# A change to a kernel

A Trainium2 kernel in Tile. Each change is traced through the code before it is run; then its result is given, and at the end why.

## The inputs

From the reference program:

~~~python
D_MODEL = 1024
BATCH = 1
SEQ = 1024
DEPTH = 1
GRID_W = 64
CTX_LEN = 256
N_MIXERS = 3
NORM_EPS = 1e-6
MOD_CHUNKS = 6
SHORT_CONV_WIDTH = 4
SHORT_CONV_PAD = (2, 1)
LRU_WIDTH = 1280
LRU_BLOCKS = 10
LRU_BLOCK = LRU_WIDTH // LRU_BLOCKS
RG_C = 8.0
HGRN_HEAD_DIM = 128
HGRN_HEADS = D_MODEL // HGRN_HEAD_DIM
HGRN_CHUNK = 32
SSD_INNER = 2 * D_MODEL
SSD_HEAD_DIM = 64
SSD_HEADS = SSD_INNER // SSD_HEAD_DIM
SSD_GROUPS = 8
SSD_HPG = SSD_HEADS // SSD_GROUPS
SSD_STATE = 128
SSD_BC = SSD_GROUPS * SSD_STATE
SSD_CONV_DIM = SSD_INNER + 2 * SSD_BC
SSD_CHUNK = 64
FFN_HIDDEN = 2816
FFN_CONV = 3
kernel_name = 'hybrid_rglru_hgrn2_ssd_convffn_dit'
~~~

The reference program's inputs, by name, type and shape:

~~~text
x: float32 [1, 1024, 1024]
c: float32 [1, 1024]
ctx: float32 [1, 256, 1024]
c_ctx: float32 [1024]
mod_w: float32 [1, 1024, 6144]
mod_b: float32 [1, 6144]
ffn_w_up: float32 [1, 1024, 5632]
ffn_conv_w: float32 [1, 3, 3, 5632]
ffn_conv_b: float32 [1, 5632]
ffn_w_down: float32 [1, 2816, 1024]
lru_w_in: float32 [1, 1024, 2560]
lru_conv_w: float32 [1, 4, 1280]
lru_conv_b: float32 [1, 1280]
lru_gate_w: float32 [1, 2, 2, 10, 128, 128]
lru_gate_b: float32 [1, 2, 2, 10, 128]
lru_lambda: float32 [1, 2, 1280]
lru_w_out: float32 [1, 1280, 1024]
hgrn_lb_logits: float32 [1, 2, 1024]
hgrn_w_in: float32 [0, 1024, 5120]
hgrn_norm_w: float32 [0, 128]
hgrn_w_out: float32 [0, 1024, 1024]
ssd_w_in: float32 [0, 1024, 6208]
ssd_conv_w: float32 [0, 4, 4096]
ssd_conv_b: float32 [0, 4096]
ssd_dt_bias: float32 [0, 2, 32]
ssd_a_log: float32 [0, 2, 32]
ssd_d: float32 [0, 32]
ssd_norm_w: float32 [0, 2048]
ssd_w_out: float32 [0, 2048, 1024]
final_norm_w: float32 [1024]
~~~

## The kernel

This version passes the check below.

~~~python
from contextlib import ExitStack
import numpy as np
import concourse.bacc as bacc
import concourse.bass as bass
import concourse.tile as tile
from concourse import mybir
from concourse.masks import make_identity
from concourse._compat import with_exitstack
F32 = mybir.dt.float32
F32R = mybir.dt.float32r
AF = mybir.ActivationFunctionType
ALU = mybir.AluOpType
ENG = mybir.EngineType
PSUM = bass.MemoryType.PSUM
NOSYNC = mybir.DependencyInfo(mybir.DependencyClass.NoSync, mybir.DependencyReason.DATA)
P = 128
D = 1024
KD = D // P
CTX = 256
LAT = 1024
NTOK = CTX + LAT
LRU = 1280
NCH = LRU // P
FH = 2816
NF = FH // P
EPS = 1e-6
GW = 64
ROWS = LAT // GW
CHUNKS = ((0, 512), (512, 512), (1024, 256))
ON_PE = {(0, 0), (1, 0)} | {(k, 1) for k in (0, 1, 2, 4, 6)}
REP = 16
AHEAD_PE = 2
AHEAD_DVE = 2
YLAG = 4
LO_DVE = {6, 7}
XSPLIT = ((0, 512), (512, 1024), (1024, NTOK))
XLO_POOL = {1}
HS_POOL = 8
GROUPS = tuple((j, j + 1) for j in range(0, NF, 2))
DOWN_LAST = {40: 3, 41: 1, 42: 2, 43: 3}
ON_ACT = {(9, 0), (9, 1)}
GL_POOL = set(range(2, 20))
SPLIT = 704
C_CW = 0
C_CB = C_CW + 4 * NCH
C_GB = C_CB + NCH
C_LAM = C_GB + 4 * NCH
C_FW = C_LAM + 2 * NCH
C_FB = C_FW + 9 * 2 * NF
C_MB = C_FB + 2 * NF
C_C = C_MB + 6 * KD
NPAR = C_C + 2 * KD
@with_exitstack
def tile_kernel(ctx: ExitStack, tc: tile.TileContext, x, cx, par, mod_b, mod1, mod2, wyx, gw, w_out, w_up, w_down, fw, out):
    nc = tc.nc
    V, S, G, T = nc.vector, nc.scalar, nc.gpsimd, nc.tensor
    act = S.activation
    load = nc.sync.dma_start
    last = [None]
    def ordered(ins):
        if last[0] is not None:
            tc.add_manual_dep(ins.ins, last[0], NOSYNC, reason="table sets")
        last[0] = ins.ins.name
        return ins
    def pool(name, bufs=1, side=None, **kw):
        return tc.alloc_tile_pool(name=name, bufs=bufs, side=side, reuse_waits="tile", **kw)
    def lo_part(eng, lo, src, hi):
        eng.tensor_tensor(lo, src, hi.bitcast(F32), op=ALU.subtract)
    def mm(o, w, r, start, stop):
        T.matmul(o, w, r, start=start, stop=stop)
    const = ctx.enter_context(tc.tile_pool(name="const", bufs=1))
    ident = const.tile([P, P], F32, name="ident")
    make_identity(nc, ident)
    ones = const.tile([P, P], F32, name="ones")
    V.memset(ones, 1.0)
    pr = const.tile([P, NPAR], F32, name="pr")
    load(pr, par)
    silu_c = const.tile([P, KD, 2], F32, name="silu_c")
    V.tensor_scalar(pr[:, C_MB + KD:C_MB + 2 * KD], pr[:, C_MB + KD:C_MB + 2 * KD], 1.0, None, op0=ALU.add)
    md1 = const.tile([P, KD, 2, 2], F32, name="md1")
    eps = const.tile([P, 1], F32, name="eps")
    V.memset(eps, EPS)
    stat = const.tile([P, 4, 26], F32, name="stat")
    def newton(rs, sd, nv, between=lambda: None):
        V.reciprocal(rs, sd)
        between()
        if rs.shape[1] == 1:
            V.scalar_tensor_tensor(sd, rs, rs, nv, op0=ALU.mult, op1=ALU.mult)
        else:
            V.tensor_tensor(sd, rs, rs, op=ALU.mult)
            V.tensor_tensor(sd, sd, nv, op=ALU.mult)
        V.scalar_tensor_tensor(rs, sd, 1.5, rs, op0=ALU.add, op1=ALU.mult)
    def rstd_of(n, srcs, junks, between=lambda: None):
        m = len(srcs)
        ss, nv, sd, rs = (stat[:, i, n:n + m] for i in range(4))
        for i, (src, junk) in enumerate(zip(srcs, junks)):
            act(junk, src, AF.Square, accum_out=ss[:, i:i + 1])
        ordered(act(sd, ss, AF.Sqrt, bias=eps, scale=1.0 / D))
        V.tensor_scalar(nv, ss, -0.5 / D, -0.5 * EPS, op0=ALU.mult, op1=ALU.add)
        newton(rs, sd, nv, between)
        return [rs[:, i:i + 1] for i in range(m)]
    dr = ctx.enter_context(tc.tile_pool(name="dr", bufs=1, space=bass.MemoryType.DRAM))
    gp = pool("gp", side="right")
    g1 = gp.tile([P, D], F32, name="g1")
    g2 = gp.tile([P, D], F32, name="g2")
    rp = pool("rp", side="right")
    sh2 = rp.tile([P, D], F32, name="sh2")
    sc2 = rp.tile([P, D], F32, name="sc2")
    hp = pool("h", side="right")
    hh = [hp.tile([P, NTOK], F32R, name=f"hh{k}") for k in range(KD)]
    hl = [hp.tile([P, NTOK], F32R, name=f"hl{k}") for k in range(KD)]
    wp = pool("w")
    ps_x = pool("ps_x", side="right", space=PSUM)
    ps_b = pool("ps_b", bufs=5, space=PSUM)
    def bank():
        return ps_b.tile([P, 512], F32, tag="pb", name="pb")
    def split(raw, lo_eng):
        wh = wp.tile([P, KD, P], F32R, tag="wh", name="wh", bufs=3)
        wl = wp.tile([P, KD, P], F32R, tag="wl", name="wl", bufs=3)
        S.copy(wh, raw)
        lo_part(lo_eng, wl, raw, wh)
        return wh, wl
    def load_weight(n):
        raw = wp.tile([P, KD, P], F32, tag="raw", name="raw", bufs=2)
        load(raw, wyx[n].rearrange("p (k m) -> p k m", k=KD))
        return raw
    def weight(n, lo_eng):
        return split(load_weight(n), lo_eng)
    def k_step_late(outs, spans, w, k):
        wh, wl = w
        for i, (ws, hs) in enumerate(((wh, hh), (wl, hh), (wh, hl))):
            for o, (a, n) in zip(outs, spans):
                mm(o, ws[:, k], hs[k][:, a:a + n], k == 0 and i == 0, k == KD - 1 and i == 2)
    def k_step(outs, spans, w, k):
        wh, wl = w
        for o, (a, n) in zip(outs, spans):
            mm(o, wh[:, k], hh[k][:, a:a + n], k == 0, False)
            mm(o, wh[:, k], hl[k][:, a:a + n], False, False)
        for o, (a, n) in zip(outs, spans):
            mm(o, wl[:, k], hh[k][:, a:a + n], False, k == KD - 1)
    YS = ((CTX, 512), (CTX + 512, 512))
    def x_outs():
        xp = ps_x.tile([P, 1536], F32, tag="xp", name="xp")
        return xp, [xp[:, a:a + n] for a, n in CHUNKS]
    p0 = pool("p0")
    xT = p0.tile([P, KD, NTOK], F32, name="xT")
    def head_load(src):
        t = p0.tile([P, D], F32, tag="ld", name="ld", bufs=8)
        load(t, src)
        return t
    def x_load(i):
        return head_load(cx[i * P:(i + 1) * P] if i < 2 else x[(i - 2) * P:(i - 1) * P])
    def mod_load(k):
        return [head_load(mod1[k, :, s * D:(s + 1) * D]) for s in range(2)]
    def mod_b1(k, s):
        return pr[:, C_MB + s * KD + k:C_MB + s * KD + k + 1]
    def mod_pe(k):
        for s in range(2):
            if (k, s) in ON_PE:
                i = 2 * k + s
                pm = pm_all[:, 2 * REP * i:2 * REP * (i + 1)]
                for kk in range(KD):
                    mm(pm.rearrange("p (r v) -> p r v", v=2), mr[k][s][:, kk * P:(kk + 1) * P], silu_c[:, kk].unsqueeze(1).to_broadcast([P, REP, 2]), kk == 0, kk == KD - 1)
                pms[k, s] = pm
    def mod_dve(k):
        for s in range(2):
            if (k, s) not in ON_PE:
                for v, row in enumerate((sh2, sc2)):
                    V.scalar_tensor_tensor(hl[KD - 1][:, :D], mr[k][s], 1.0, row, op0=ALU.mult, op1=ALU.mult, accum_out=md1[:, k, s, v:v + 1])
                V.tensor_scalar(md1[:, k, s], md1[:, k, s], mod_b1(k, s), None, op0=ALU.add)
    def modulate(k):
        for s in range(2):
            if (k, s) in ON_PE:
                act(md1[:, k, s], pms.pop((k, s))[:, :2], AF.Identity, bias=mod_b1(k, s))
        hf = xT[:, k]
        for v, t in ((1, slice(0, CTX)), (0, slice(CTX, NTOK))):
            act(hf[:, t], hf[:, t], AF.Identity, bias=md1[:, k, 0, v:v + 1], scale=md1[:, k, 1, v:v + 1])
        last[0] = S.copy(hh[k], hf).ins.name
        lo_part(V if k in LO_DVE else G, hl[k], hf, hh[k])
    def evac(p):
        for j, pts in zip((2 * p, 2 * p + 1), tps.pop(p)):
            for q, pt in enumerate(pts):
                o, pv = xT[:, 4 * q:4 * q + 4, j * P:(j + 1) * P], pt.rearrange("p (a b) -> p a b", a=4)
                (V.tensor_copy if j % 2 or q else S.copy)(o, pv)
                yield
    mr, pms, tps = {}, {}, {}
    def mod_start(k):
        mod_dve(k)
        mod_pe(k)
    with tc.manual_schedule(engines={ENG.PE, ENG.DVE, ENG.Activation}):
        act(silu_c, pr[:, C_C:].rearrange("p (t k) -> p k t", t=2), AF.Silu)
        act(stat[:, 0, :1], eps, AF.Sqrt)
        xts = [x_load(j) for j in range(4)]
        bp, _ = x_outs()
        bcs = [bp[:, :512], bp[:, 512:1024], bp[:, 1024:], bank()]
        for i, pb in enumerate(bcs):
            v, q = divmod(i, 2)
            for k in range(4):
                dg = xT[:, i, k * P:(k + 1) * P]
                V.tensor_scalar(dg, ident, silu_c[:, 4 * q + k, v:v + 1], None, op0=ALU.mult)
                mm(pb[:, k * P:(k + 1) * P], ones, dg, True, True)
        pm_all = bank()
        for p in range(5):
            js = (2 * p, 2 * p + 1)
            ev = evac(p - 1) if p else iter(())
            rss = rstd_of(2 * p, xts[2 * p:2 * p + 2], [(hh[j] if j < KD else hl[j - KD])[:, :D] for j in js], lambda: next(ev, None))
            tps[p] = []
            for a in range(2):
                if (p, a) == (4, 0):
                    mod_pe(0)
                xt = xts[2 * p + a]
                if a:
                    G.tensor_tensor(xt, xt, rss[a].to_broadcast([P, D]), op=ALU.mult)
                else:
                    V.tensor_scalar(xt, xt, rss[a], None, op0=ALU.mult)
                pts = [bank(), bank()]
                for k in range(KD):
                    T.transpose(pts[k // 4][:, k % 4 * P:(k % 4 + 1) * P], xt[:, k * P:(k + 1) * P], ident)
                tps[p].append(pts)
                next(ev, None)
            for _ in ev:
                pass
            if p == 1:
                for i, pb in enumerate(bcs):
                    (S.copy if i < 2 else V.tensor_copy)((sh2, sc2)[i // 2][:, i % 2 * 512:i % 2 * 512 + 512], pb)
            if p < 3:
                xts += [x_load(2 * p + j) for j in (4, 5)]
            if p == 2:
                w_x = load_weight(NCH)
            if p >= 2:
                mr[p - 2] = mod_load(p - 2)
        w_y = load_weight(0)
        mr.update((k, mod_load(k)) for k in range(3, KD))
        for _ in evac(4):
            pass
        n_pe, n_dve = 1, 0
        w_x = split(w_x, G)
        def mods_to(a, b):
            nonlocal n_pe, n_dve
            while n_dve < min(a, KD):
                mod_dve(n_dve)
                n_dve += 1
            while n_pe < min(b, KD):
                mod_pe(n_pe)
                n_pe += 1
        mods_to(1, 1)
        modulate(0)
        mods_to(1 + AHEAD_DVE, 2)
        xp, xo0 = x_outs()
        y0 = [bank(), bank()]
        for k in range(KD + YLAG):
            if k == 0:
                w_y = split(w_y, G)
            if k + 1 < KD:
                modulate(k + 1)
            mods_to(k + 2 + AHEAD_DVE, k + 2 + AHEAD_PE)
            if k < KD:
                k_step_late(xo0, CHUNKS, w_x, k)
            if k >= YLAG:
                k_step(y0, YS, w_y, k - YLAG)
    NL = 2 * NCH
    lam = pr[:, C_LAM:C_LAM + NL]
    sp = const.tile([P, 6, NL], F32, name="sp")
    ordered(act(sp[:, 0], lam, AF.Abs))
    ordered(act(sp[:, 0], sp[:, 0], AF.Exp, scale=-1.0))
    V.tensor_scalar(sp[:, 1], sp[:, 0], 2.0, None, op0=ALU.add)
    V.reciprocal(sp[:, 1], sp[:, 1])
    V.tensor_tensor(sp[:, 1], sp[:, 1], sp[:, 0], op=ALU.mult)
    V.tensor_tensor(sp[:, 2], sp[:, 1], sp[:, 1], op=ALU.mult)
    V.memset(sp[:, 3], 1.0 / 19.0)
    for n in (17, 15, 13, 11, 9, 7, 5, 3, 1):
        V.tensor_tensor(sp[:, 3], sp[:, 3], sp[:, 2], op=ALU.mult)
        V.tensor_scalar(sp[:, 3], sp[:, 3], 1.0 / n, None, op0=ALU.add)
    V.scalar_tensor_tensor(sp[:, 3], sp[:, 3], 2.0, sp[:, 1], op0=ALU.mult, op1=ALU.mult)
    V.tensor_scalar(sp[:, 0], lam, -1.0, 0.0, op0=ALU.mult, op1=ALU.max)
    V.tensor_tensor(sp[:, 3], sp[:, 3], sp[:, 0], op=ALU.add)
    V.tensor_scalar(sp[:, 4], sp[:, 3], -8.0, None, op0=ALU.mult)
    V.tensor_scalar(sp[:, 5], sp[:, 3], 4.0, None, op0=ALU.mult)
    p0.release()
    gwp = pool("gwp")
    wk = pool("wk")
    mp = pool("mp")
    def mod_part(cols):
        acc = mp.tile([P, 512], F32, tag="macc", name="macc", bufs=2)
        G.memset(acc, 0.0)
        load(acc[0:1], mod_b[:, cols + 2 * D:cols + 2 * D + 512])
        for kk in range(KD):
            r = mp.tile([P, 512], F32, tag="mraw", name="mraw", bufs=3)
            load(r, mod2[kk * P:(kk + 1) * P, cols:cols + 512])
            V.scalar_tensor_tensor(acc, r, silu_c[:, kk, 0:1], acc, op0=ALU.mult, op1=ALU.add)
        return acc
    def mod_row(dst, cols, add):
        acc = mod_part(cols)
        pb = bank()
        mm(pb, ones, acc, True, True)
        V.tensor_scalar(dst[:, cols % D:cols % D + 512], pb, add, None, op0=ALU.add)
    mods = [lambda n=n, c=c: mod_row((g1, sh2, sc2, g2)[n], n * D + c, float(n == 2)) for n in range(4) for c in (0, 512)]
    rgd = dr.tile([NCH - 2, P, LAT], F32, name="rgd")
    rgd2 = [dr.tile([P, LAT], F32, name=f"rgd{t}") for t in (NCH - 2, NCH - 1)]
    def gate_weight(t):
        raw = wp.tile([P, 4, P], F32, tag="raw", name="raw", bufs=2)
        load(raw, gw[t].rearrange("p (k m) -> p k m", k=4))
        wh = gwp.tile([P, 4, P], F32R, tag="gh", name="gwh")
        wl = gwp.tile([P, 4, P], F32R, tag="gl", name="gwl")
        S.copy(wh, raw)
        lo_part(G, wl, raw, wh)
        return wh, wl
    def y_done(yb):
        gy = wk.tile([P, LAT], F32, tag="gy", name="gy", bufs=2)
        for q in range(2):
            ordered(act(gy[:, q * 512:(q + 1) * 512], yb[q], AF.Gelu_apprx_tanh))
        return gy
    def y_mm(w):
        yb = [bank(), bank()]
        for q in range(2):
            for k in range(KD):
                k_step(yb[q:q + 1], YS[q:q + 1], w, k)
        return yb
    def conv(t, xp):
        cw = [pr[:, C_CW + t * 4 + i:C_CW + t * 4 + i + 1] for i in range(4)]
        cb = pr[:, C_CB + t:C_CB + t + 1]
        xc = wk.tile([P, NTOK], F32, tag="xc", name="xc")
        act(xc, xp[:, :NTOK], AF.Identity, bias=cb, scale=cw[2])
        for tap in (0, 1, 3):
            s = tap - 2
            for a, b in ((0, CTX), (CTX, NTOK)):
                oa, ob = max(a, a - s), min(b, b - s)
                V.scalar_tensor_tensor(xc[:, oa:ob], xp[:, oa + s:ob + s], cw[tap], xc[:, oa:ob], op0=ALU.mult, op1=ALU.add)
        xh = wk.tile([P, NTOK], F32R, tag="xh", name="xh")
        xl = wk.tile([P, NTOK], F32R, tag="xl", name="xl")
        for i, (a, b) in enumerate(XSPLIT):
            S.copy(xh[:, a:b], xc[:, a:b])
            lo_part(G if i in XLO_POOL else V, xl[:, a:b], xc[:, a:b], xh[:, a:b])
        return xc, xh, xl
    sigs = []
    def gates(t, xc, xh, xl, wh, wl):
        sigs.clear()
        r_t, i_t = {}, {}
        for d in range(2):
            for g in range(2):
                j = 2 * d + g
                gb = pr[:, C_GB + j * NCH + t:C_GB + j * NCH + t + 1]
                dst = wk.tile([P, NTOK], F32, tag="rb"[g], name="rb"[g], bufs=2)
                (r_t, i_t)[g][d] = dst
                bs = [bank() for _ in CHUNKS]
                for b, (a, n) in zip(bs, CHUNKS):
                    mm(b[:, :n], wh[:, j], xh[:, a:a + n], True, False)
                    mm(b[:, :n], wh[:, j], xl[:, a:a + n], False, False)
                    mm(b[:, :n], wl[:, j], xh[:, a:a + n], False, True)
                for b, (a, n) in zip(bs, CHUNKS):
                    o = dst[:, a:a + n] if g == 0 else b[:, :n]
                    sigs.append(ordered(act(o, b[:, :n], AF.Sigmoid, bias=gb)).ins.name)
                    if g:
                        V.tensor_tensor(dst[:, a:a + n], b[:, :n], xc[:, a:a + n], op=ALU.mult)
        return r_t, i_t
    def recur(t, r_t, i_t, gy):
        a_t = {}
        for d in range(2):
            c = d * NCH + t
            a_t[d] = wk.tile([P, NTOK], F32, tag="a", name="a", bufs=2)
            ordered(act(a_t[d], r_t[d], AF.Exp, scale=sp[:, 4, c:c + 1]))
            ordered(act(r_t[d], r_t[d], AF.Tanh, scale=sp[:, 5, c:c + 1]))
        for d in range(2):
            ordered(act(r_t[d], r_t[d], AF.Sqrt))
            V.scalar_tensor_tensor(r_t[d], a_t[d], 1.0, r_t[d], op0=ALU.add, op1=ALU.mult)
            V.tensor_tensor(i_t[d], i_t[d], r_t[d], op=ALU.mult)
            at, bt = a_t[d], i_t[d]
            if d == 0:
                V.tensor_tensor_scan(at, at, bt, 0.0, op0=ALU.mult, op1=ALU.add)
            else:
                V.tensor_tensor_scan(at[:, CTX - 1::-1], at[:, CTX - 1::-1], bt[:, CTX - 1::-1], 0.0, op0=ALU.mult, op1=ALU.add)
                V.tensor_tensor_scan(at[:, NTOK - 1:CTX - 1:-1], at[:, NTOK - 1:CTX - 1:-1], bt[:, NTOK - 1:CTX - 1:-1], at[:, 0:1], op0=ALU.mult, op1=ALU.add)
        hs = wk.tile([P, LAT], F32, tag="hs", name="hs", bufs=2)
        V.tensor_tensor(hs, a_t[0][:, CTX:], a_t[1][:, CTX:], op=ALU.add)
        (G if t < HS_POOL else V).tensor_tensor(hs, hs, gy, op=ALU.mult)
        load(rgd[t] if t < NCH - 2 else rgd2[t - NCH + 2], hs)
        return hs
    wpairs = {}
    def wo_pair(pl, c, m, after=None, lo=G):
        raw = wp.tile([P, 2, 512], F32, tag="raw", name="wor", bufs=2)
        load(raw, w_out[2 * m * P:(2 * m + 2) * P, c * 512:(c + 1) * 512].rearrange("(k p) n -> p k n", p=P))
        wh = pl.tile([P, 2, 512], F32R, tag="wh", name="woh", bufs=3)
        wl = pl.tile([P, 2, 512], F32R, tag="wl", name="wol", bufs=3)
        ins = S.copy(wh, raw)
        if after:
            tc.add_manual_dep(ins.ins, after, NOSYNC, reason="keep the gates first")
        lo_part(lo, wl, raw, wh)
        wpairs[c, m] = wh, wl
    def rg_part(i, c, hi):
        pl = op0 if c == 0 and i % 4 >= 2 else op
        gh = pl.tile([P, NCH, P], F32R, tag="rgh", name="rgh", bufs=2)
        gl = pl.tile([P, NCH, P], F32R, tag="rgl", name="rgl", bufs=2)
        raw = pl.tile([P, NCH - 2, P], F32, tag="rgr", name="rgr")
        cols = slice(i * P, (i + 1) * P)
        load(raw, rgd[:, :, cols].rearrange("t p n -> p t n"))
        hi(gh[:, :NCH - 2], raw)
        lo_part(V, gl[:, :NCH - 2], raw, gh[:, :NCH - 2])
        m = 1 + c
        r2 = op.tile([P, 2, P], F32, tag="rg2", name="rg2", bufs=2)
        for j in range(m):
            load(r2[:, j], rgd2[j][:, cols])
        S.copy(gh[:, NCH - 2:NCH - 2 + m], r2[:, :m])
        lo_part(V, gl[:, NCH - 2:NCH - 2 + m], r2[:, :m], gh[:, NCH - 2:NCH - 2 + m])
        return gh, gl
    wg = gate_weight(0)
    wx = weight(NCH + 1, G)
    xs = conv(0, xp)
    gy = y_done(y0)
    wy = weight(1, G)
    for t in range(NCH):
        r_t, i_t = gates(t, *xs, *wg)
        if t < NCH - 1:
            wg = gate_weight(t + 1)
            xp, xo = x_outs()
            for k in range(KD):
                k_step(xo, CHUNKS, wx, k)
            if t < NCH - 2:
                wx = weight(NCH + t + 2, G)
            xs = conv(t + 1, xp)
            recur(t, r_t, i_t, gy)
            yb = y_mm(wy)
            if t < NCH - 2:
                wy = weight(t + 2, G)
            gy = y_done(yb)
            if t == NCH - 2:
                for m in range(2):
                    wo_pair(wp, 0, m)
        else:
            mp.release()
            hp.release()
            op = pool("op", side="right")
            op0 = pool("op0", side="right")
            rg_first = [rg_part(0, 0, V.tensor_copy)]
            for m in range(2, 5):
                wo_pair(op, 0, m, sigs[3 * m - 2])
            hs = recur(t, r_t, i_t, gy)
            rg_first += [rg_part(i, 0, V.tensor_copy) for i in range(1, 4)]
        if 0 < t <= len(mods):
            mods[t - 1]()
    ps_x.release()
    r9h = op0.tile([P, LAT], F32R, name="r9h")
    r9l = op0.tile([P, LAT], F32R, name="r9l")
    S.copy(r9h, hs)
    lo_part(V, r9l, hs, r9h)
    wo_pair(wp, 1, 0)
    wk.release()
    gwp.release()
    x1p = pool("x1")
    x1 = [x1p.tile([P, D], F32, name=f"x1_{i}") for i in range(KD)]
    def weight_up(n):
        raw = wp.tile([P, KD, P], F32, tag="raw", name="raw", bufs=2)
        load(raw, w_up[n].rearrange("p (k m) -> p k m", k=KD))
        return split(raw, G)
    tiles = [n for j in range(NF) for n in (j, NF + j)]
    wu = {}
    us = {}
    def up_psum(pos):
        return (ps_u2 if pos % 3 == 2 else ps_u).tile([P, LAT], F32, tag="u", name="u")
    def up_k(pos, u, q, k):
        wh, wl = wu[tiles[pos]]
        o, s = u[:, q * 512:(q + 1) * 512], slice(q * 512, (q + 1) * 512)
        mm(o, wh[:, k], h2h[:, k, s], k == 0, False)
        mm(o, wh[:, k], h2l[:, k, s], False, False)
        mm(o, wl[:, k], h2h[:, k, s], False, k == KD - 1)
    for c in range(2):
        cs = slice(c * 512, (c + 1) * 512)
        if c:
            op0.release()
            ps_b.release()
            ps_d = pool("ps_d", bufs=2, space=PSUM)
            ps_u = pool("ps_u", bufs=2, space=PSUM)
            ps_t = pool("ps_t", bufs=2, side="right", space=PSUM)
            h2p = pool("h2")
            h2h = h2p.tile([P, KD, LAT], F32R, name="h2h")
            h2l = h2p.tile([P, KD, LAT], F32R, name="h2l")
        for i in range(KD):
            if c == 0:
                load(x1[i], x[i * P:(i + 1) * P])
            rgs = rg_first[i] if c == 0 and i < 4 else rg_part(i, c, S.copy)
            pb = ps_d.tile([P, 512], F32, tag="pd", name="pd") if c else bank()
            for k in range(NCH):
                wh, wl = wpairs[c, k // 2]
                if c == 0 and k == NCH - 1:
                    gh, gl = (r[:, i * P:(i + 1) * P] for r in (r9h, r9l))
                else:
                    gh, gl = (r[:, k] for r in rgs)
                mm(pb, gh, wh[:, k % 2], k == 0, False)
                mm(pb, gl, wh[:, k % 2], False, False)
                mm(pb, gh, wl[:, k % 2], False, k == NCH - 1)
            V.tensor_tensor(pb, pb, g1[:, cs], op=ALU.mult)
            V.tensor_tensor(x1[i][:, cs], pb, x1[i][:, cs], op=ALU.add)
            if c == 0:
                continue
            if i == KD - 1:
                wu[tiles[1]] = weight_up(tiles[1])
                for p in range(2):
                    us[p] = up_psum(p)
                    for k in range(KD):
                        up_k(p, us[p], 0, k)
            xn = op.tile([P, D], F32, tag="xn", name="xn", bufs=2)
            rs, = rstd_of(10 + i, [x1[i]], [xn])
            V.scalar_tensor_tensor(xn, x1[i], rs, sc2, op0=ALU.mult, op1=ALU.mult)
            V.tensor_tensor(xn, xn, sh2, op=ALU.add)
            for q in range(2):
                pt = ps_t.tile([P, 512], F32, tag="pt", name="pt")
                for j in range(4):
                    k = 4 * q + j
                    T.transpose(pt[:, j * P:(j + 1) * P], xn[:, k * P:(k + 1) * P], ident)
                pv = pt.rearrange("p (k n) -> p k n", k=4)
                oh, ol = (t[:, 4 * q:4 * q + 4, i * P:(i + 1) * P] for t in (h2h, h2l))
                S.copy(oh, pv)
                lo_part(V, ol, pv, oh)
        if c == 0:
            for m in range(1, 5):
                wo_pair(wp if m == 1 else op, 1, m, None, V)
            wu[tiles[0]] = weight_up(tiles[0])
    for p in range(2):
        for k in range(KD):
            up_k(p, us[p], 1, k)
    op.release()
    rp.release()
    ps_t.release()
    ps_u2 = pool("ps_u2", side="right", space=PSUM)
    fp = pool("fp", side="right")
    TAPS = [(dy, dx) for dy in (-1, 0, 1) for dx in (-1, 0, 1) if (dy, dx) != (0, 0)]
    def conv2d(pos):
        n = tiles[pos]
        u = us.pop(pos)
        acc = fp.tile([P, LAT], F32, tag="acc", name="acc", bufs=3)
        def w(dy, dx):
            c = C_FW + (3 * (dy + 1) + dx + 1) * 2 * NF + n
            return pr[:, c:c + 1]
        act(acc, u, AF.Identity, bias=pr[:, C_FB + n:C_FB + n + 1], scale=w(0, 0))
        uv = u.rearrange("p (a b) -> p a b", b=GW)
        av = acc.rearrange("p (a b) -> p a b", b=GW)
        for dy, dx in TAPS:
            r0, r1 = max(0, -dy), ROWS - max(0, dy)
            c0, c1 = max(0, -dx), GW - max(0, dx)
            o = av[:, r0:r1, c0:c1]
            V.scalar_tensor_tensor(o, uv[:, r0 + dy:r1 + dy, c0 + dx:c1 + dx], w(dy, dx), o, op0=ALU.mult, op1=ALU.add)
        return acc
    gs, ws = {}, {}
    def down_weight(j, c):
        pl, n, tags = (fp, 512, ("dr", "dh", "dl")) if c is not None else (wp, D, ("raw", "wh", "wl"))
        cs = slice(c * 512, (c + 1) * 512) if c is not None else slice(0, D)
        raw, wh, wl = (pl.tile([P, n], dt, tag=tag, name=tag, bufs=nb)
                       for tag, dt, nb in zip(tags, (F32, F32R, F32R), (2, 4, 4) if c is not None else (2, 3, 3)))
        load(raw, w_down[j * P:(j + 1) * P, cs])
        G.tensor_tensor(raw, raw, g2[:, cs], op=ALU.mult)
        S.copy(wh, raw)
        lo_part(G, wl, raw, wh)
        for q in range(2) if c is None else (c,):
            o = q * 512 if c is None else 0
            ws[j, q] = wh[:, o:o + 512], wl[:, o:o + 512]
    def down(group, i, c, idle_act=False):
        pd = ps_d.tile([P, 512], F32, tag="pd", name="pd")
        ts = slice(i * P, (i + 1) * P)
        for m, j in enumerate(group):
            (wh, wl), (gh, gl) = ws[j, c], gs[j]
            mm(pd, gh[:, ts], wh, m == 0, False)
            mm(pd, gl[:, ts], wh, False, False)
            mm(pd, gh[:, ts], wl, False, m == len(group) - 1)
        xs = x1[i][:, c * 512:(c + 1) * 512]
        if idle_act:
            t = fp.tile([P, 512], F32, tag="dr", name="dt", bufs=2)
            S.copy(t, pd)
            G.tensor_tensor(xs, t, xs, op=ALU.add)
        else:
            V.tensor_tensor(xs, pd, xs, op=ALU.add)
    def prepare(g, c):
        return lambda: [down_weight(j, c) for j in GROUPS[g]]
    NG = len(GROUPS)
    todo = [(0, prepare(0, 0)), (0, prepare(0, 1))]
    for g in range(NG - 1):
        for c in range(2):
            todo += [(1, lambda g=g, i=i, c=c: down(GROUPS[g], i, c, (g, c) in ON_ACT)) for i in range(KD)]
            if g + 1 < NG - 1:
                todo.append((0, prepare(g + 1, c)))
    todo.reverse()
    def down_step(n):
        while n and todo:
            is_product, f = todo.pop()
            f()
            n -= is_product
    for pos in range(len(tiles)):
        n_down = 0 if pos < 5 else DOWN_LAST.get(pos, 4)
        if pos == 4:
            down_step(0)
        if pos > 1:
            us[pos] = up_psum(pos)
            for q in range(2):
                for k in range(KD):
                    up_k(pos, us[pos], q, k)
                    if k % 4 == 3 and n_down:
                        down_step(1)
                        n_down -= 1
        wu.pop(tiles[pos])
        if pos + 2 < len(tiles):
            wu[tiles[pos + 2]] = weight_up(tiles[pos + 2])
        else:
            down_weight(GROUPS[-1][pos + 2 - len(tiles)], None)
        acc = conv2d(pos)
        if pos % 2 == 0:
            aa = acc
        else:
            ordered(act(aa, aa, AF.Silu))
            V.tensor_tensor(aa, aa, acc, op=ALU.mult)
            gh = fp.tile([P, LAT], F32R, tag="gh", name="gh", bufs=4)
            gl = fp.tile([P, LAT], F32R, tag="gl", name="gl", bufs=4)
            S.copy(gh, aa)
            lo_part(G if pos // 2 in GL_POOL else V, gl, aa, gh)
            gs[pos // 2] = gh, gl
    down_step(len(todo))
    fwb = g1
    load(fwb, fw.to_broadcast([P, D]))
    for i in range(KD):
        o = fp.tile([P, D], F32, tag="acc", name="o", bufs=3)
        ss, nv, sd, rs = (stat[:, j, 18 + i:19 + i] for j in range(4))
        for c, part in enumerate((ss, sd)):
            cs = slice(c * 512, (c + 1) * 512)
            down(GROUPS[-1], i, c)
            act(o[:, cs], x1[i][:, cs], AF.Square, accum_out=part)
            if (i, c) != (KD - 1, 1):
                G.tensor_tensor(x1[i][:, cs], x1[i][:, cs], fwb[:, cs], op=ALU.mult)
            if c == 0:
                V.tensor_scalar(nv, ss, -0.5 / D, -0.5 * EPS, op0=ALU.mult, op1=ALU.add)
                V.tensor_scalar(ss, ss, 1.0 / D, EPS, op0=ALU.mult, op1=ALU.add)
        ordered(act(rs, sd, AF.Sqrt, bias=ss, scale=1.0 / D))
        V.scalar_tensor_tensor(nv, sd, -0.5 / D, nv, op0=ALU.mult, op1=ALU.add)
        newton(sd, rs, nv)
        rs = sd
        rows = out[i * P:(i + 1) * P]
        if i < KD - 1:
            V.tensor_scalar(o[:, :SPLIT], x1[i][:, :SPLIT], rs, None, op0=ALU.mult)
            S.mul(o[:, SPLIT:], x1[i][:, SPLIT:], rs)
            load(rows, o)
        else:
            S.mul(o[:, :512], x1[i][:, :512], rs)
            S.dma_start(rows[:, :512], o[:, :512])
            V.scalar_tensor_tensor(o[:, 512:], x1[i][:, 512:], rs, fwb[:, 512:], op0=ALU.mult, op1=ALU.mult)
            load(rows[:, 512:], o[:, 512:])
    for pl in (fp, gp, h2p, x1p, wp):
        pl.release()
    for pl in (ps_u2, ps_u, ps_d):
        pl.release()
def kernel(*, x, c, ctx, c_ctx, mod_w, mod_b, ffn_w_up, ffn_conv_w, ffn_conv_b, ffn_w_down, lru_w_in, lru_conv_w,
           lru_conv_b, lru_gate_w, lru_gate_b, lru_lambda, lru_w_out, final_norm_w, **unused):
    def cols(a):
        return np.asarray(a).reshape(-1, P).T
    def tiles(w):
        n = w.shape[1] // P
        return np.ascontiguousarray(w.reshape(KD, P, n, P).transpose(2, 1, 0, 3).reshape(n, P, KD * P))
    from concourse.bass_utils import run_bass_kernel_spmd
    arr = np.asarray
    mod_w = arr(mod_w)[0]
    par = np.concatenate([
        cols(arr(lru_conv_w)[0].reshape(4, NCH, P).transpose(1, 0, 2)),
        cols(lru_conv_b), cols(lru_gate_b), cols(lru_lambda), cols(ffn_conv_w), cols(ffn_conv_b), cols(mod_b),
        cols(c), cols(c_ctx)], axis=1)
    assert par.shape == (P, NPAR)
    mod1 = np.empty((KD, P, 2, D), np.float32)
    for k in range(KD):
        for s in range(2):
            w = mod_w[:, s * D + k * P:s * D + (k + 1) * P]
            mod1[k, :, s] = w.reshape(KD, P, P).transpose(1, 0, 2).reshape(P, D) if (k, s) in ON_PE else w.T
    gate = arr(lru_gate_w)[0].reshape(4, NCH, P, P).transpose(1, 2, 0, 3).reshape(NCH, P, 4 * P)
    ins = {
        "x": arr(x)[0], "cx": arr(ctx)[0], "par": par, "mod_b": arr(mod_b),
        "mod1": mod1.reshape(KD, P, 2 * D), "mod2": mod_w[:, 2 * D:],
        "wyx": tiles(arr(lru_w_in)[0]), "gw": gate, "w_out": arr(lru_w_out)[0], "w_up": tiles(arr(ffn_w_up)[0]),
        "w_down": arr(ffn_w_down)[0], "fw": arr(final_norm_w).reshape(1, D),
    }
    ins = {k: np.ascontiguousarray(v) for k, v in ins.items()}
    nc = bacc.Bacc("TRN2", target_bir_lowering=False, num_devices=1)
    aps = {k: nc.dram_tensor(f"{k}_dram", v.shape, mybir.dt.from_np(v.dtype), kind="ExternalInput").ap() for k, v in ins.items()}
    out = nc.dram_tensor("out_0_dram", (LAT, D), F32, kind="ExternalOutput").ap()
    with tile.TileContext(nc) as tc:
        tile_kernel(tc, *[aps[k] for k in ins], out)
    nc.finalize()
    r = run_bass_kernel_spmd(nc, [{f"{k}_dram": v for k, v in ins.items()}], core_ids=[0])
    return r.results[0]["out_0_dram"].reshape(1, LAT, D)
~~~

## The check

Each version is built for the chip and then run in the instruction-level simulator with its race detector on. The run must end, and the outputs must be finite and agree with the reference within bounds. A version can fail by a data race, a semaphore race, a deadlock, NaN or inf, wrong values, a read of memory that it has not written, or a refusal by the build. The simulator fills memory that was never written with NaN and refuses most reads of bytes that still belong to an earlier tile. Tile gives a tile its slot at its first write; tiles of one tag take their slots in the order in which the code first writes them, while other ready work may be reordered; a deadlock over slots is found when the kernel is built. The race detector takes semaphore waits and drains, with what follows from them, as order. Queue order serves between TensorE's matmuls and transposes, except in the row-tile case below; on another engine it does not order a compute instruction's write after an earlier compute instruction's read, whatever the distance. It also counts as data races, when nothing orders them, two engines on one PSUM bank and 32-partition quadrant, reads included; two matmuls from different row tiles of one tiling mode into one bank and quadrant; and two Pool instructions in which different Q7 cores both read or both write the same 16 partitions, the cores being counted from each operand's start partition. A wait on an engine's compute instruction covers its earlier compute instructions. Most reads of SBUF or PSUM bytes last written under another tensor's name are refused, padding included.

## Change 1, to the kernel above

~~~diff
--- before.py
+++ after.py
@@ -258,24 +258,6 @@
                 k_step_late(xo0, CHUNKS, w_x, k)
             if k >= YLAG:
                 k_step(y0, YS, w_y, k - YLAG)
-    NL = 2 * NCH
-    lam = pr[:, C_LAM:C_LAM + NL]
-    sp = const.tile([P, 6, NL], F32, name="sp")
-    ordered(act(sp[:, 0], lam, AF.Abs))
-    ordered(act(sp[:, 0], sp[:, 0], AF.Exp, scale=-1.0))
-    V.tensor_scalar(sp[:, 1], sp[:, 0], 2.0, None, op0=ALU.add)
-    V.reciprocal(sp[:, 1], sp[:, 1])
-    V.tensor_tensor(sp[:, 1], sp[:, 1], sp[:, 0], op=ALU.mult)
-    V.tensor_tensor(sp[:, 2], sp[:, 1], sp[:, 1], op=ALU.mult)
-    V.memset(sp[:, 3], 1.0 / 19.0)
-    for n in (17, 15, 13, 11, 9, 7, 5, 3, 1):
-        V.tensor_tensor(sp[:, 3], sp[:, 3], sp[:, 2], op=ALU.mult)
-        V.tensor_scalar(sp[:, 3], sp[:, 3], 1.0 / n, None, op0=ALU.add)
-    V.scalar_tensor_tensor(sp[:, 3], sp[:, 3], 2.0, sp[:, 1], op0=ALU.mult, op1=ALU.mult)
-    V.tensor_scalar(sp[:, 0], lam, -1.0, 0.0, op0=ALU.mult, op1=ALU.max)
-    V.tensor_tensor(sp[:, 3], sp[:, 3], sp[:, 0], op=ALU.add)
-    V.tensor_scalar(sp[:, 4], sp[:, 3], -8.0, None, op0=ALU.mult)
-    V.tensor_scalar(sp[:, 5], sp[:, 3], 4.0, None, op0=ALU.mult)
     p0.release()
     gwp = pool("gwp")
     wk = pool("wk")
@@ -289,12 +271,14 @@
             load(r, mod2[kk * P:(kk + 1) * P, cols:cols + 512])
             V.scalar_tensor_tensor(acc, r, silu_c[:, kk, 0:1], acc, op0=ALU.mult, op1=ALU.add)
         return acc
-    def mod_row(dst, cols, add):
-        acc = mod_part(cols)
+    def mod_sum(acc):
         pb = bank()
         mm(pb, ones, acc, True, True)
-        V.tensor_scalar(dst[:, cols % D:cols % D + 512], pb, add, None, op0=ALU.add)
-    mods = [lambda n=n, c=c: mod_row((g1, sh2, sc2, g2)[n], n * D + c, float(n == 2)) for n in range(4) for c in (0, 512)]
+        return pb
+    def mod_done(n, c, pb):
+        dst = (g1, sh2, sc2, g2)[n]
+        V.tensor_scalar(dst[:, c:c + 512], pb, float(n == 2), None, op0=ALU.add)
+    mods = [(n, c) for n in range(4) for c in (0, 512)]
     rgd = dr.tile([NCH - 2, P, LAT], F32, name="rgd")
     rgd2 = [dr.tile([P, LAT], F32, name=f"rgd{t}") for t in (NCH - 2, NCH - 1)]
     def gate_weight(t):
@@ -310,22 +294,20 @@
         for q in range(2):
             ordered(act(gy[:, q * 512:(q + 1) * 512], yb[q], AF.Gelu_apprx_tanh))
         return gy
-    def y_mm(w):
-        yb = [bank(), bank()]
-        for q in range(2):
-            for k in range(KD):
-                k_step(yb[q:q + 1], YS[q:q + 1], w, k)
-        return yb
-    def conv(t, xp):
-        cw = [pr[:, C_CW + t * 4 + i:C_CW + t * 4 + i + 1] for i in range(4)]
-        cb = pr[:, C_CB + t:C_CB + t + 1]
+    def y_half(yb, q, w):
+        for k in range(KD):
+            k_step(yb[q:q + 1], YS[q:q + 1], w, k)
+    def conv_centre(t, xp):
         xc = wk.tile([P, NTOK], F32, tag="xc", name="xc")
-        act(xc, xp[:, :NTOK], AF.Identity, bias=cb, scale=cw[2])
+        act(xc, xp[:, :NTOK], AF.Identity, bias=pr[:, C_CB + t:C_CB + t + 1], scale=pr[:, C_CW + t * 4 + 2:C_CW + t * 4 + 3])
+        return xc
+    def conv_taps(t, xp, xc):
         for tap in (0, 1, 3):
             s = tap - 2
             for a, b in ((0, CTX), (CTX, NTOK)):
                 oa, ob = max(a, a - s), min(b, b - s)
-                V.scalar_tensor_tensor(xc[:, oa:ob], xp[:, oa + s:ob + s], cw[tap], xc[:, oa:ob], op0=ALU.mult, op1=ALU.add)
+                V.scalar_tensor_tensor(xc[:, oa:ob], xp[:, oa + s:ob + s], pr[:, C_CW + t * 4 + tap:C_CW + t * 4 + tap + 1], xc[:, oa:ob], op0=ALU.mult, op1=ALU.add)
+    def conv_split(xc):
         xh = wk.tile([P, NTOK], F32R, tag="xh", name="xh")
         xl = wk.tile([P, NTOK], F32R, tag="xl", name="xl")
         for i, (a, b) in enumerate(XSPLIT):
@@ -333,48 +315,48 @@
             lo_part(G if i in XLO_POOL else V, xl[:, a:b], xc[:, a:b], xh[:, a:b])
         return xc, xh, xl
     sigs = []
-    def gates(t, xc, xh, xl, wh, wl):
-        sigs.clear()
-        r_t, i_t = {}, {}
-        for d in range(2):
-            for g in range(2):
-                j = 2 * d + g
-                gb = pr[:, C_GB + j * NCH + t:C_GB + j * NCH + t + 1]
-                dst = wk.tile([P, NTOK], F32, tag="rb"[g], name="rb"[g], bufs=2)
-                (r_t, i_t)[g][d] = dst
-                bs = [bank() for _ in CHUNKS]
-                for b, (a, n) in zip(bs, CHUNKS):
-                    mm(b[:, :n], wh[:, j], xh[:, a:a + n], True, False)
-                    mm(b[:, :n], wh[:, j], xl[:, a:a + n], False, False)
-                    mm(b[:, :n], wl[:, j], xh[:, a:a + n], False, True)
-                for b, (a, n) in zip(bs, CHUNKS):
-                    o = dst[:, a:a + n] if g == 0 else b[:, :n]
-                    sigs.append(ordered(act(o, b[:, :n], AF.Sigmoid, bias=gb)).ins.name)
-                    if g:
-                        V.tensor_tensor(dst[:, a:a + n], b[:, :n], xc[:, a:a + n], op=ALU.mult)
-        return r_t, i_t
-    def recur(t, r_t, i_t, gy):
-        a_t = {}
-        for d in range(2):
-            c = d * NCH + t
-            a_t[d] = wk.tile([P, NTOK], F32, tag="a", name="a", bufs=2)
-            ordered(act(a_t[d], r_t[d], AF.Exp, scale=sp[:, 4, c:c + 1]))
-            ordered(act(r_t[d], r_t[d], AF.Tanh, scale=sp[:, 5, c:c + 1]))
-        for d in range(2):
-            ordered(act(r_t[d], r_t[d], AF.Sqrt))
-            V.scalar_tensor_tensor(r_t[d], a_t[d], 1.0, r_t[d], op0=ALU.add, op1=ALU.mult)
-            V.tensor_tensor(i_t[d], i_t[d], r_t[d], op=ALU.mult)
-            at, bt = a_t[d], i_t[d]
-            if d == 0:
-                V.tensor_tensor_scan(at, at, bt, 0.0, op0=ALU.mult, op1=ALU.add)
-            else:
-                V.tensor_tensor_scan(at[:, CTX - 1::-1], at[:, CTX - 1::-1], bt[:, CTX - 1::-1], 0.0, op0=ALU.mult, op1=ALU.add)
-                V.tensor_tensor_scan(at[:, NTOK - 1:CTX - 1:-1], at[:, NTOK - 1:CTX - 1:-1], bt[:, NTOK - 1:CTX - 1:-1], at[:, 0:1], op0=ALU.mult, op1=ALU.add)
+    def gate_mm(xs, w, d, g):
+        _, xh, xl = xs
+        wh, wl = w
+        j = 2 * d + g
+        bs = [bank() for _ in CHUNKS]
+        for b, (a, n) in zip(bs, CHUNKS):
+            mm(b[:, :n], wh[:, j], xh[:, a:a + n], True, False)
+            mm(b[:, :n], wh[:, j], xl[:, a:a + n], False, False)
+            mm(b[:, :n], wl[:, j], xh[:, a:a + n], False, True)
+        return bs
+    def gate_sig(t, d, g, bs):
+        j = 2 * d + g
+        gb = pr[:, C_GB + j * NCH + t:C_GB + j * NCH + t + 1]
+        dst = wk.tile([P, NTOK], F32, tag="rb"[g], name="rb"[g], bufs=2)
+        for b, (a, n) in zip(bs, CHUNKS):
+            o = dst[:, a:a + n] if g == 0 else b[:, :n]
+            sigs.append(ordered(act(o, b[:, :n], AF.Sigmoid, bias=gb)).ins.name)
+        return dst
+    def gate_mul(dst, bs, xc):
+        for b, (a, n) in zip(bs, CHUNKS):
+            V.tensor_tensor(dst[:, a:a + n], b[:, :n], xc[:, a:a + n], op=ALU.mult)
+    def decay(t, d, r):
+        c = d * NCH + t
+        a = wk.tile([P, NTOK], F32, tag="a", name="a", bufs=2)
+        ordered(act(a, r, AF.Exp, scale=sp[:, 4, c:c + 1]))
+        ordered(act(r, r, AF.Tanh, scale=sp[:, 5, c:c + 1]))
+        return a
+    def recur(d, a, r, b):
+        V.scalar_tensor_tensor(r, a, 1.0, r, op0=ALU.add, op1=ALU.mult)
+        V.tensor_tensor(b, b, r, op=ALU.mult)
+        if d == 0:
+            V.tensor_tensor_scan(a, a, b, 0.0, op0=ALU.mult, op1=ALU.add)
+        else:
+            V.tensor_tensor_scan(a[:, CTX - 1::-1], a[:, CTX - 1::-1], b[:, CTX - 1::-1], 0.0, op0=ALU.mult, op1=ALU.add)
+            V.tensor_tensor_scan(a[:, NTOK - 1:CTX - 1:-1], a[:, NTOK - 1:CTX - 1:-1], b[:, NTOK - 1:CTX - 1:-1], a[:, 0:1], op0=ALU.mult, op1=ALU.add)
+    def both(t, a_t):
         hs = wk.tile([P, LAT], F32, tag="hs", name="hs", bufs=2)
         V.tensor_tensor(hs, a_t[0][:, CTX:], a_t[1][:, CTX:], op=ALU.add)
+        return hs
+    def gated(t, hs, gy):
         (G if t < HS_POOL else V).tensor_tensor(hs, hs, gy, op=ALU.mult)
         load(rgd[t] if t < NCH - 2 else rgd2[t - NCH + 2], hs)
-        return hs
     wpairs = {}
     def wo_pair(pl, c, m, after=None, lo=G):
         raw = wp.tile([P, 2, 512], F32, tag="raw", name="wor", bufs=2)
@@ -402,41 +384,117 @@
         S.copy(gh[:, NCH - 2:NCH - 2 + m], r2[:, :m])
         lo_part(V, gl[:, NCH - 2:NCH - 2 + m], r2[:, :m], gh[:, NCH - 2:NCH - 2 + m])
         return gh, gl
-    wg = gate_weight(0)
-    wx = weight(NCH + 1, G)
-    xs = conv(0, xp)
-    gy = y_done(y0)
-    wy = weight(1, G)
-    for t in range(NCH):
-        r_t, i_t = gates(t, *xs, *wg)
-        if t < NCH - 1:
+    NL = 2 * NCH
+    lam = pr[:, C_LAM:C_LAM + NL]
+    sp = const.tile([P, 6, NL], F32, name="sp")
+    def softplus_lambda():
+        ordered(act(sp[:, 0], lam, AF.Abs))
+        ordered(act(sp[:, 0], sp[:, 0], AF.Exp, scale=-1.0))
+        V.tensor_scalar(sp[:, 1], sp[:, 0], 2.0, None, op0=ALU.add)
+        V.reciprocal(sp[:, 1], sp[:, 1])
+        V.tensor_tensor(sp[:, 1], sp[:, 1], sp[:, 0], op=ALU.mult)
+        V.tensor_tensor(sp[:, 2], sp[:, 1], sp[:, 1], op=ALU.mult)
+        V.memset(sp[:, 3], 1.0 / 19.0)
+        for n in (17, 15, 13, 11, 9, 7, 5, 3, 1):
+            V.tensor_tensor(sp[:, 3], sp[:, 3], sp[:, 2], op=ALU.mult)
+            V.tensor_scalar(sp[:, 3], sp[:, 3], 1.0 / n, None, op0=ALU.add)
+        V.scalar_tensor_tensor(sp[:, 3], sp[:, 3], 2.0, sp[:, 1], op0=ALU.mult, op1=ALU.mult)
+        V.tensor_scalar(sp[:, 0], lam, -1.0, 0.0, op0=ALU.mult, op1=ALU.max)
+        V.tensor_tensor(sp[:, 3], sp[:, 3], sp[:, 0], op=ALU.add)
+        V.tensor_scalar(sp[:, 4], sp[:, 3], -8.0, None, op0=ALU.mult)
+        V.tensor_scalar(sp[:, 5], sp[:, 3], 4.0, None, op0=ALU.mult)
+    with tc.manual_schedule(engines={ENG.PE, ENG.DVE, ENG.Activation, ENG.Pool}):
+        xc = conv_centre(0, xp)
+        wg = gate_weight(0)
+        wx = weight(NCH + 1, G)
+        conv_taps(0, xp, xc)
+        xs = conv_split(xc)
+        gy = y_done(y0)
+        softplus_lambda()
+        prev = None
+        macc = None
+        def gate(d, g):
+            bs = gate_mm(xs, wg, d, g)
+            (r_t, b_t)[g][d] = dst = gate_sig(t, d, g, bs)
+            return dst, bs
+        for t in range(NCH - 1):
+            r_t, b_t = {}, {}
+            xp, xo = x_outs()
+            ks = iter(range(KD))
+            def x_steps(n):
+                for _ in range(n):
+                    k_step(xo, CHUNKS, wx, next(ks))
+            gate(0, 0)
+            x_steps(1)
+            if prev:
+                recur(0, prev[1][0], prev[2][0], prev[3][0])
+            i0 = gate(0, 1)
+            gate_mul(*i0, xs[0])
+            if prev:
+                recur(1, prev[1][1], prev[2][1], prev[3][1])
+                hs = both(prev[0], prev[1])
+            wy = weight(t + 1, G)
+            x_steps(2)
+            gate(1, 0)
+            if t < NCH - 2:
+                wx_next = weight(NCH + t + 2, G)
+            x_steps(1)
+            i1 = gate(1, 1)
+            gate_mul(*i1, xs[0])
             wg = gate_weight(t + 1)
-            xp, xo = x_outs()
-            for k in range(KD):
-                k_step(xo, CHUNKS, wx, k)
+            if prev:
+                gated(prev[0], hs, prev[4])
+            if 0 < t <= len(mods):
+                macc = mod_part(mods[t - 1][0] * D + mods[t - 1][1])
+            x_steps(4)
+            a_t = {0: decay(t, 0, r_t[0])}
+            xc = conv_centre(t + 1, xp)
+            a_t[1] = decay(t, 1, r_t[1])
+            for d in range(2):
+                ordered(act(r_t[d], r_t[d], AF.Sqrt))
+            conv_taps(t + 1, xp, xc)
+            yb = [bank(), bank()]
+            y_half(yb, 0, wy)
+            pm = mod_sum(macc) if macc is not None else None
+            y_half(yb, 1, wy)
+            xs = conv_split(xc)
+            gy_next = y_done(yb)
+            if pm is not None:
+                mod_done(*mods[t - 1], pm)
+                macc = None
             if t < NCH - 2:
-                wx = weight(NCH + t + 2, G)
-            xs = conv(t + 1, xp)
-            recur(t, r_t, i_t, gy)
-            yb = y_mm(wy)
-            if t < NCH - 2:
-                wy = weight(t + 2, G)
-            gy = y_done(yb)
-            if t == NCH - 2:
-                for m in range(2):
-                    wo_pair(wp, 0, m)
-        else:
-            mp.release()
-            hp.release()
-            op = pool("op", side="right")
-            op0 = pool("op0", side="right")
-            rg_first = [rg_part(0, 0, V.tensor_copy)]
-            for m in range(2, 5):
-                wo_pair(op, 0, m, sigs[3 * m - 2])
-            hs = recur(t, r_t, i_t, gy)
-            rg_first += [rg_part(i, 0, V.tensor_copy) for i in range(1, 4)]
-        if 0 < t <= len(mods):
-            mods[t - 1]()
+                wx = wx_next
+            prev = t, a_t, r_t, b_t, gy
+            gy = gy_next
+        t = NCH - 1
+        r_t, b_t = {}, {}
+        gate(0, 0)
+        recur(0, prev[1][0], prev[2][0], prev[3][0])
+        i0 = gate(0, 1)
+        gate_mul(*i0, xs[0])
+        recur(1, prev[1][1], prev[2][1], prev[3][1])
+        hs = both(prev[0], prev[1])
+        gate(1, 0)
+        i1 = gate(1, 1)
+        gated(prev[0], hs, prev[4])
+        gate_mul(*i1, xs[0])
+    for m in range(2):
+        wo_pair(wp, 0, m)
+    mp.release()
+    hp.release()
+    op = pool("op", side="right")
+    op0 = pool("op0", side="right")
+    rg_first = [rg_part(0, 0, V.tensor_copy)]
+    for m in range(2, 5):
+        wo_pair(op, 0, m, sigs[-1])
+    a_t = [decay(t, d, r_t[d]) for d in range(2)]
+    for d in range(2):
+        ordered(act(r_t[d], r_t[d], AF.Sqrt))
+    for d in range(2):
+        recur(d, a_t[d], r_t[d], b_t[d])
+    hs = both(t, a_t)
+    gated(t, hs, gy)
+    rg_first += [rg_part(i, 0, V.tensor_copy) for i in range(1, 4)]
     ps_x.release()
     r9h = op0.tile([P, LAT], F32R, name="r9h")
     r9l = op0.tile([P, LAT], F32R, name="r9l")
~~~

### Trace

1. Hunks in order.
 - `lam`/`sp`/softplus block removed from before `p0.release()`; it returns later as `softplus_lambda`, same `const` tile `sp` [P,6,20].
 - `mod_row` is split into `mod_sum` (one bank, tag `pb`) and `mod_done` (writes g1/sh2/sc2/g2); `mods` becomes (n, c) pairs.
 - `y_mm` becomes `y_half`; `conv` becomes `conv_centre`, `conv_taps`, `conv_split` (tags xc, xh, xl, one buffer each).
 - `gates` and `recur` become `gate_mm`, `gate_sig`, `gate_mul`, `decay`, `recur`, `both`, `gated` (tags r, b, a, hs, two each).
 - The main loop is software-pipelined under `manual_schedule` with PE, DVE, Activation and Pool. `recur` of t-1 runs inside iteration t; the last trip is peeled; `wo_pair(wp, 0, m)` moves after the loop.

2. Is `sp` written before it is read? `softplus_lambda()` runs after `gy = y_done(y0)`, and the first reader is `decay(0, 0, ...)`, with `scale=sp[:, 4, c:c + 1]`. The Abs, Exp and DVE chain is the old text, ending in `sp[:, 4]` and `sp[:, 5]`. `lam` views `pr`, loaded at the start. The bytes are written under the same name.

3. Modulation rows. Before: `cols = n*D + c`, destination `cols % D`, which is c. Now `mod_part(mods[t - 1][0] * D + mods[t - 1][1])` and `dst[:, c:c + 512]`, with add `float(n == 2)`. Trips t = 1..8 of `range(NCH - 1)` = 0..8 cover all eight entries. At t = 0 `macc` is None and `pm` is None. After use `macc = None`. All eight are complete.

4. Index and weight chain. x steps: 1+2+1+4 = 8 = KD. At t=0 `wx` is weight 11 (channel 1); `wx_next = weight(NCH + t + 2)` gives 12 for channel 2. At t=7 it is 19, used at t=8 for channel 9. `wy = weight(t + 1)` feeds `gy_next` for t+1. `wg` is replaced only after `gate(1, 1)`, and `xs` only after `conv_split`. `prev` stores `gy` before `gy = gy_next`, so `gated(prev[0], hs, prev[4])` pairs matching channels. In `gate`, the chained assignment stores the tile into `r_t` for g=0 and `b_t` for g=1; the closure reads current `t`, `xs`, `wg`. The trip through t=8 and the peeled t=9 agree with the old indices.

5. Slots of tag r (two). At t=1, `gate(0, 0)` first-writes a third r tile by the Activation sigmoid, while r_t[0] and r_t[1] of t=0 are still to be read by `recur(0, ...)` and `recur(1, ...)`, which the code places afterwards. Does this close a cycle? The sigmoid waits for DVE's `recur(0)`. That needs a, r and b of t=0: Exp, Tanh and Sqrt, all earlier on Activation, and `gate_mul`, earlier on DVE. DVE work in front of it is `conv_taps`, the `conv_split` subtractions and, from t=1 on, `mod_done`; their sources are Activation's xh copies (earlier), PE's `mod_sum` (before `gate(0, 0)`) and xp. Nothing there needs the waiting sigmoid.

6. Does this form accept a slot freed by later-written code? In the unchanged head at p=1, five banks are held (`bcs[3]` and four of `tps[0]`). The evacuation in `rstd_of` frees one, and the second of `pts = [bank(), bank()]` needs the copy issued by `next(ev, None)` after the transposes. That block builds, so such a wait is resolved per engine. The r wait has the same shape and is acyclic by step 5. `gate(1, 0)` comes after `recur(1, ...)`, so its slot is free by code order.

7. Other wk tags. b: the first write is `gate_mul(*i0, ...)` on DVE, after `recur(0, prev)`, the last reader of the old b[0]; likewise i1 after `recur(1)`. a: `decay` comes after `both(prev)`. gy: at trip t the two slots hold t-1 and t; t-1 is consumed by `gated` before `y_done(yb)`. hs: written at `both`, stored by `gated`, two slots. xc: the old one is last read by `gate_mul(*i1, xs[0])`, before `conv_centre(t + 1, xp)`. xh/xl: the old ones are last read by `gate(1, 1)` on PE, before `conv_split`. All back-pointing.

8. PSUM. xp takes three banks and `ps_b` five. Gates hold three each, released by sigmoid (g=0) or `gate_mul` (g=1). `gate(0, 1)` takes the two free and one freed by gate(0,0)'s sigmoid, which waits only as in step 5. PE then blocks, but the DVE `recur(0)` it indirectly awaits uses no new PE work. At the tail yb[0], pm and yb[1] are first written in that order and need three banks; gate banks drain through DVE `gate_mul` ahead of `mod_part`. xp's next first write, `x_steps(1)`, follows the Activation and DVE reads of the old xp. Each 512-column tile is its own bank, so no two engines share one unordered: Activation's in-place sigmoid and DVE's multiply are ordered through the tile.

9. Weight slots (wh/wl three, raw two). Sequence: w_x, w_y, weight 11; then wy at t=0 takes w_x's slot and `wx_next` takes w_y's, both finished before the loop. In trip t live are wx, wy, wx_next: three. The wy of trip t takes the slot of trip t-1's wx, whose last k_step is past. gh/gl (one): `gate_weight(t + 1)` waits for `gate(1, 1)`, already issued on PE. The Pool order (wy, wx_next, wg low parts, `gated`, memset, xl part) has sources that never need a later Pool operation: `gated` needs `both`, which precedes DVE's wait on the memset through `mod_part`.

10. Operand legality. Pool touches SBUF only: weight low parts, hs times gy, memset and xl. PSUM writes are fp32 matmul outputs and fp32 sigmoids. `gated` on Pool spans all partitions from 0, so the same core serves each 16, and dependencies on those tiles are tracked.

11. Peeled end. t=9: the gates run; `recur` of 8 and `gated(8)` go to `rgd2[0]` on V since 8 ≥ HS_POOL. `rg_part(0, 0)` then reads `rgd` 0..7 and `rgd2[0]`, all written. `rgd2[1]` is written by the last `gated` and read only when c=1. `sigs[-1]` names a sigmoid already issued, so that edge points backward. `hp.release()` follows every matmul on hh/hl. `wo_pair(wp, 0, m)` twice and `(wp, 1, 0)` take three wh slots, as consumed by `wpairs`. `hs` for `r9h` is the final `both` result.

12. Values: `recur` keeps (a+1)·r, then b·r, then the scans, with both Sqrt ahead; the convolution keeps tap order 0, 1, 3 over the centre. The arithmetic is the old one.

13. Weighing: no race, unwritten read or illegal operand was found. The riskiest new access is the r tile first written by the sigmoid of `gate(0, 0)` before `recur(0, prev...)` in code; `recur`'s sources, closed by the Sqrt loop of the earlier trip, leave no cycle. A slot deadlock remains the main doubt. The forecast is a pass.

Verdict before the run: it passes the check (chance of passing: 87 in 100).

### Result

The version passed the check. It also gave the right result on a Trainium2 chip.

## Why change 1 passed

A near version deadlocked:

~~~text
DeadlockException: Deadlock detected!
Tile mraw_1103 (needed by I-1104, InstDMACopy from kernel.py::271) is waiting for a slot of tag 'mraw' (without tag= or offset=, a tile's tag is its name) of pool 'mp' (bufs=3); all of that tag's slots are held by mraw_1094, mraw_1097, mraw_1100.
Tile gwh_788 (needed by I-790, InstTensorCopy from kernel.py::289) is waiting for a slot of tag 'gh' of pool 'gwp' (bufs=1); all of that tag's slots are held by gwh_660.
Tile raw_1009 (needed by I-1010, InstDMACopy from kernel.py::125) is waiting for a slot of tag 'raw' (without tag= or offset=, a tile's tag is its name) of pool 'w' (bufs=2); all of that tag's slots are held by raw_786, raw_808.
[cut]
~~~

From that version to this one:

~~~diff
--- before.py
+++ after.py
@@ -436,5 +436,4 @@
             wy = weight(t + 1, G)
             x_steps(2)
-            wg_next = gate_weight(t + 1)
             gate(1, 0)
             if t < NCH - 2:
@@ -443,4 +442,5 @@
             i1 = gate(1, 1)
             gate_mul(*i1, xs[0])
+            wg = gate_weight(t + 1)
             if prev:
                 gated(prev[0], hs, prev[4])
@@ -463,5 +463,4 @@
                 mod_done(*mods[t - 1], pm)
                 macc = None
-            wg = wg_next
             if t < NCH - 2:
                 wx = wx_next
~~~

It holds because the single `gh`/`gl` slot is refilled only after the old gate weights' last use is behind it in code. `wg = gate_weight(t + 1)` stands after `i1 = gate(1, 1)` and `gate_mul(*i1, xs[0])`. Its `S.copy(wh, raw)` then waits for matmuls whose banks come free through sigmoids and multiplies already queued.

The near version called `gate_weight(t + 1)` before `gate(1, 0)`. The message shows `gwh_788`, needed by I-790, waiting for `gwh_660`, the one slot of tag `gh`. Under `manual_schedule` the copy precedes the sigmoids of `gate(1, 0)` on Activation. The copy needs `gate(1, 1)`'s matmuls finished. These need three of five `pb` banks while `gate(1, 0)` holds three until its sigmoids run. Those sit behind the copy. The bank link is likely: the printed message names no bank. The waits for `raw` (held by `raw_786`, `raw_808`) and `mraw` are likely consequences.

The rule is from the code and the message: with one buffer on hand-ordered queues, a refill must not be queued ahead of work that the old tile's last use needs. The other new wait, `gate(0, 0)`'s sigmoid for an r slot, is acyclic because `recur(0, ...)` takes inputs produced earlier. The chip run was also right.

The trace in hindsight. The forecast was right. Step 9 decided it: `gate_weight(t + 1)` "waits for `gate(1, 1)`, already issued on PE", which is the very order the near version broke; step 8 gives the bank count of three against five. Step 5's list of DVE work leaves out `mod_part`, whose sources are DMA loads and a Pool memset, so its conclusion stands. Step 6 rested partly on a guess about the builder, drawn from the head that builds; the result settles that the r wait is accepted, along with the slot-deadlock doubt of step 13.

To carry over. When a hand-ordered loop prefetches into a one-buffer tag, check that the refill stands after the last use of the old tile, and that this use needs no bank freed by work queued behind the refill.
